# A change to a kernel

A Trainium2 kernel in Tile for eight cores. Each change is traced through the code before it is run; then its result is given, and at the end why.

## The inputs

From the reference program:

~~~python
D_MODEL = 1024
BATCH = 1
SEQ = 256
DEPTH = 2
HEAD_DIM = 64
EPS = 1e-6
A_HEADS = 4
A_PATTERNS = ((128, 1), (512, 4), (2048, 16))
A_BLOCK = 128
ROPE_THETA = 500000.0
ROPE_DIM = HEAD_DIM // 4
R_HEADS = 4
R_QK_DIM = 64
R_V_DIM = 128
R_CHUNK = 128
R_ROPE_THETA = 10000.0
S_CHANNELS = 256
S_GROUP = 16
S_GROUPS = S_CHANNELS // S_GROUP
S_STATE = 64
A_WIDTH = A_HEADS * HEAD_DIM
R_WIDTH = R_HEADS * R_V_DIM
MIX_WIDTH = A_WIDTH + R_WIDTH + S_CHANNELS
IN_SPLITS = (A_WIDTH, A_WIDTH, A_WIDTH, R_HEADS * R_QK_DIM, R_HEADS * R_QK_DIM, R_WIDTH, R_WIDTH, S_CHANNELS)
IN_COLS = sum(IN_SPLITS)
D_FF = 2816
N_EXPERTS = 8
TOP_K = 2
D_FF_EXPERT = 3584
kernel_name = "hybrid_dilated_retention_s5_moe_block"
_drawn_inputs = setup_float32
def setup_float32(seed: int = 0) -> dict:
    key = jax.random.key(0)
    ks = iter(jax.random.split(key, 32))
    f32 = jnp.float32
    L = DEPTH
    NE = (DEPTH + 1) // 2
    NO = DEPTH // 2
    G, P = S_GROUPS, S_STATE
    def nrm(shape, scale):
        return jax.random.normal(next(ks), shape, f32) * scale
    return {
        "x": nrm((BATCH, SEQ, D_MODEL), 1.0),
        "norm1_g": 1.0 + nrm((L, D_MODEL), 0.02),
        "w_in": nrm((L, D_MODEL, IN_COLS), D_MODEL ** -0.5),
        "q_norm_g": 1.0 + nrm((L, HEAD_DIM), 0.02),
        "k_norm_g": 1.0 + nrm((L, HEAD_DIM), 0.02),
        "ret_gn_g": 1.0 + nrm((L, R_WIDTH), 0.02),
        "ssm_a_re": -0.5 + nrm((L, G, P), 0.01),
        "ssm_a_im": jnp.pi * jnp.arange(P, dtype=f32)[None, None, :] + nrm((L, G, P), 0.01),
        "ssm_b_re": nrm((L, G, P, S_GROUP), (2 * S_GROUP) ** -0.5),
        "ssm_b_im": nrm((L, G, P, S_GROUP), (2 * S_GROUP) ** -0.5),
        "ssm_c_re": nrm((L, G, S_GROUP, P), 0.5),
        "ssm_c_im": nrm((L, G, S_GROUP, P), 0.5),
        "ssm_d": nrm((L, S_CHANNELS), 0.5),
        "ssm_log_dt": jax.random.uniform(next(ks), (L, G), f32, math.log(1e-3), math.log(1e-1)),
        "ssm_glu_w": nrm((L, S_CHANNELS, S_CHANNELS), S_CHANNELS ** -0.5),
        "ssm_glu_b": nrm((L, S_CHANNELS), 0.01),
        "w_out": nrm((L, MIX_WIDTH, D_MODEL), MIX_WIDTH ** -0.5),
        "norm2_g": 1.0 + nrm((L, D_MODEL), 0.02),
        "ffn_w_gate": nrm((NE, D_MODEL, D_FF), D_MODEL ** -0.5),
        "ffn_w_up": nrm((NE, D_MODEL, D_FF), D_MODEL ** -0.5),
        "ffn_w_down": nrm((NE, D_FF, D_MODEL), D_FF ** -0.5),
        "moe_router": nrm((NO, D_MODEL, N_EXPERTS), D_MODEL ** -0.5),
        "moe_w_gate": nrm((NO, N_EXPERTS, D_MODEL, D_FF_EXPERT), D_MODEL ** -0.5),
        "moe_w_up": nrm((NO, N_EXPERTS, D_MODEL, D_FF_EXPERT), D_MODEL ** -0.5),
        "moe_w_down": nrm((NO, N_EXPERTS, D_FF_EXPERT, D_MODEL), D_FF_EXPERT ** -0.5),
    }
def setup_float32(seed=0):
    import zlib
    import numpy as np
    out = dict(_drawn_inputs(seed))
    spreads = {}
    factors = {'q_norm_g': 8.0, 'k_norm_g': 8.0, 'ssm_a_re': 39.228, 'ssm_glu_b': 22.123}
    for name, (base, spread) in spreads.items():
        noise = np.random.default_rng([zlib.crc32(name.encode()), seed]).standard_normal(out[name].shape)
        drawn = base * np.exp(spread * noise) if base else spread * noise
        out[name] = jnp.asarray(drawn.astype(out[name].dtype))
    for name, factor in factors.items():
        out[name] = (out[name] * factor).astype(out[name].dtype)
    return out
def setup_inputs():
    return {k: jnp.asarray(v).astype(jnp.bfloat16) for k, v in setup_float32(0).items()}
~~~

## The kernel

This version passes the check below. Parts that the changes do not touch are left out, as marked.

~~~python
import ml_dtypes
import numpy as np
import concourse.bass as bass
from concourse import mybir
BF = mybir.dt.bfloat16
HF = mybir.dt.float16
F32 = mybir.dt.float32
AF = mybir.ActivationFunctionType
OP = mybir.AluOpType
AXX = mybir.AxisListType.X
CORES = ("core_a", "core_b", "hbm")
GROUPS = [list(range(8))]
EPS = 1e-6
NEG = -1e30
W_EARLY = 480 + 256 + 256
W_LATE = 64 + 2
SLOT = 8192
def input_shard_spec():
    return {
        "ssm_a_re": (None, CORES, None),
        "ssm_a_im": (None, CORES, None),
        "ssm_b_re": (None, CORES, None, None),
# ... lines 23 to 35 left out
def rope_table(theta, rot):
    half = rot // 2
    inv = np.power(np.float32(theta), -np.arange(half, dtype=np.float32) * np.float32(2.0) / np.float32(rot))
    ang = np.arange(256, dtype=np.float32)[:, None] * inv[None, :].astype(np.float32)
    c, s = np.cos(ang.astype(np.float64)), np.sin(ang.astype(np.float64))
    return np.concatenate([c, c], 1), np.concatenate([-s, s], 1)
# ... lines 42 to 50 left out
    early = np.zeros((8, 128, W_EARLY), np.float32)
    late = np.zeros((128, W_LATE), np.float32)
# ... lines 53 to 71 left out
def kernel(tc, ins, outs):
    nc = tc.nc
    V, S, G, T = nc.vector, nc.scalar, nc.gpsimd, nc.tensor
    pid = nc.partition_id()
# ... lines 76 to 80 left out
    d_late = nc.inline_tensor(l_np, name="tab_late")
    d_rank = nc.inline_tensor(u_np, name="tab_rank")
    d_time = nc.inline_tensor(t_np, name="tab_time")
    d_eye = nc.inline_tensor(np.eye(128, dtype=np.float32), name="tab_eye")
    SYNC = mybir.DependencyInfo(mybir.DependencyClass.Sync, mybir.DependencyReason.DATA)
    big_cm = tc.sbuf_pool(name="big", bufs=1)
    persist_cm = tc.sbuf_pool(name="persist", bufs=1)
    psum_mm_cm = tc.tile_pool(name="psmm", bufs=4, space=bass.MemoryType.PSUM)
    psum_tp_cm = tc.tile_pool(name="pstp", bufs=2, space=bass.MemoryType.PSUM)
    psum_ac_cm = tc.tile_pool(name="psac", bufs=2, space=bass.MemoryType.PSUM)
    big = big_cm.__enter__()
    persist = persist_cm.__enter__()
    psmm = psum_mm_cm.__enter__()
    pstp = psum_tp_cm.__enter__()
    psac = psum_ac_cm.__enter__()
    def mm_tile(name):
        return psmm.tile([128, 512], F32, name=name, tag="mm")
    def ac_tile(name):
        return psac.tile([128, 512], F32, name=name, tag="ac")
    def at(shape, dt, name, off):
        return big.tile(shape, dt, name=name, tag=name, offset=off)
    h_mine = persist.tile([128, 256], F32, name="h_mine")
    identb = persist.tile([128, 128], BF, name="identb")
    identh = persist.tile([128, 128], HF, name="identh")
    identf = persist.tile([128, 128], F32, name="identf")
    onesf = persist.tile([128, 128], F32, name="onesf")
    gT = persist.tile([128, 40], F32, name="gT")
    gmine = persist.tile([128, 4], F32, name="gmine")
    wr = persist.tile([128, 8], BF, name="wr")
    wrg = persist.tile([128, 8], F32, name="wrg")
    late = persist.tile([128, W_LATE], F32, name="late")
    iot = persist.tile([128, 256], BF, name="iot")
    uxb = persist.tile([128, 2, 256], BF, name="uxb")
    early_cm = tc.sbuf_pool(name="early", bufs=1)
    early = early_cm.__enter__()
    wk_cm = tc.sbuf_pool(name="work", bufs=1)
    wk = wk_cm.__enter__()
    def wt(shape, dt, name, bufs=1):
        return wk.tile(shape, dt, name=name, tag=name, bufs=bufs)
    WIN = 14 * SLOT
    FFO = WIN + 9728
    SECT = [("U", 0, [(2304, 32, pid)]), ("K", 512, [(256, 64, head), (1024, 64, head)]),
# ... lines 123 to 125 left out
    def bulk(dst, src_, throttle=True):
        i = nc.sync.dma_start(out=dst, in_=src_)
        if throttle:
            if len(chain) >= 3:
                tc.add_manual_dep(i.ins, chain[-3].ins.name, SYNC, reason="bulk loads leave the queue to exchanges")
            chain.append(i)
    def load_win(l, before_gate=None):
        wv = ins["w_in"][l].rearrange("(k p) c -> p k c", p=128)
        w = {}
        for nm, off, parts in SECT:
            if nm == "G" and before_gate is not None:
                before_gate()
            wid = sum(p[1] for p in parts)
            w[nm] = at([128, 8, wid], BF, f"win{l}{nm}", WIN + off)
            d = 0
            for base, n, idx in parts:
                bulk(w[nm][:, :, d:d + n], wv[:, :, bass.ds(idx * n + base, n)], l == 1)
                d += n
        return w
    zt = wk.tile([128, 512], BF, name="zt", tag="zh")
    V.memset(zt[:], 0.0)
    one1 = early.tile([128, 1], F32, name="one1")
    V.memset(one1[:], 0.0)
    x_sb = at([128, 2, 1024], BF, "x_sb", 12 * SLOT)
    nc.sync.dma_start(out=x_sb[:], in_=ins["x"][0].rearrange("(t p) d -> p t d", p=128))
    nc.scalar.dma_start(out=identf[:], in_=d_eye[:, :])
    dum0 = early.tile([128, 1], F32, name="dum0")
    with tc.manual_schedule(engines={mybir.EngineType.Activation}):
        S.activation(dum0[:], one1[:], AF.Exp)
    rows = early.tile([20, 128], BF, name="rows")
    rows2 = early.tile([20, 128], BF, name="rows2")
    nc.sync.dma_start(out=rows[0:16, :], in_=ins["norm1_g"][:, :].rearrange("l (k p) -> (l k) p", p=128))
    nc.sync.dma_start(out=rows[16:18, :], in_=ins["ssm_a_re"][:, :, :].rearrange("l g p -> l (g p)"))
    nc.sync.dma_start(out=rows[18:20, :], in_=ins["ssm_a_im"][:, :, :].rearrange("l g p -> l (g p)"))
    ldt = early.tile([128, 2], BF, name="ldt")
    with nc.allow_non_contiguous_dma(reason="per-state parameters"):
        for g in range(2):
            nc.scalar.dma_start(out=ldt[64 * g:64 * g + 64, :],
                                in_=ins["ssm_log_dt"][:, g].partition_broadcast(64))
    ttab = at([128, 256], F32, "ttab", 11 * SLOT)
    nc.scalar.dma_start(out=ttab[:], in_=d_time[:, :])
    tab = early.tile([128, W_EARLY], F32, name="tab")
    def load_tab():
        nc.sync.dma_start(out=tab[:], in_=d_early[bass.ds(pid * 128, 128), :])
    win = [load_win(0, load_tab), None]
    bri = early.tile([128, 2, 2, 16], BF, name="bri")
    nc.sync.dma_start(out=bri[:, :, 0, :], in_=ins["ssm_b_re"][:, :, :, :].rearrange("l g p c -> (g p) l c"))
    nc.sync.dma_start(out=bri[:, :, 1, :], in_=ins["ssm_b_im"][:, :, :, :].rearrange("l g p c -> (g p) l c"))
    cbd = early.tile([32, 2, 2, 128], BF, name="cbd")
    V.memset(cbd[:], 0.0)
    for g in range(2):
        for ri, nm in enumerate(("ssm_c_re", "ssm_c_im")):
            nc.sync.dma_start(out=cbd[16 * g:16 * g + 16, :, ri, 64 * g:64 * g + 64],
                              in_=ins[nm][:, g].rearrange("l c p -> c l p"))
    gq = early.tile([128, 2, 2, 64], BF, name="gq")
    nc.sync.dma_start(out=gq[:, :, 0, :], in_=ins["q_norm_g"][:, :].partition_broadcast(128))
    nc.sync.dma_start(out=gq[:, :, 1, :], in_=ins["k_norm_g"][:, :].partition_broadcast(128))
    nc.sync.dma_start(out=rows2[0:16, :], in_=ins["norm2_g"][:, :].rearrange("l (k p) -> (l k) p", p=128))
    nc.sync.dma_start(out=rows2[16:20, :], in_=ins["ssm_glu_b"][:, :].rearrange("l (k p) -> (l k) p", p=128))
    gng = early.tile([128, 2, 128], BF, name="gng")
    nc.sync.dma_start(out=gng[:], in_=ins["ret_gn_g"][:, bass.ds(head * 128, 128)].partition_broadcast(128))
    dsk = early.tile([128, 2, 32], BF, name="dsk")
    nc.sync.dma_start(out=dsk[:], in_=ins["ssm_d"][:, :].partition_broadcast(128))
    gluw = early.tile([128, 2, 2, 256], BF, name="gluw")
    wo = early.tile([128, 2, 8, 128], BF, name="wo")
    def load_out(l):
        bulk(gluw[:, l], ins["ssm_glu_w"][l].rearrange("(k p) c -> p k c", p=128))
        bulk(wo[:, l], ins["w_out"][l].rearrange("(k p) c -> p k c", p=128))
    load_out(0)
    fg = at([128, 8, 352], BF, "fg", FFO)
    fu = at([128, 8, 352], BF, "fu", FFO + 5632)
    fd = at([128, 3, 1024], BF, "fd", FFO + 11264)
    fact = at([128, 3, 256], HF, "fact", FFO + 17408)
    for kh in range(2):
        ks = slice(4 * kh, 4 * kh + 4)
        bulk(fg[:, ks], ins["ffn_w_gate"][0].rearrange("(k p) c -> p k c", p=128)[:, ks])
        bulk(fu[:, ks], ins["ffn_w_up"][0].rearrange("(k p) c -> p k c", p=128)[:, ks])
    bulk(fd[:, 0:2, :], ins["ffn_w_down"][0, 0:256].rearrange("(k p) c -> p k c", p=128))
    bulk(fd[0:96, 2, :], ins["ffn_w_down"][0, 256:352])
    gv = ins["moe_w_gate"][0, 0].rearrange("(k p) f -> p k f", p=128)
    uv = ins["moe_w_up"][0, 0].rearrange("(k p) f -> p k f", p=128)
    dv = ins["moe_w_down"][0, 0].rearrange("(k p) d -> p k d", p=128)
    def load_gu(nm, view, q, slot):
        t = at([128, 8, 512], BF, f"{nm}{q}", slot * SLOT)
        for kh in range(4):
            bulk(t[:, 2 * kh:2 * kh + 2, :], view[:, 2 * kh:2 * kh + 2, 512 * q:512 * q + 512])
        return t
    def load_d(q, slot):
        t = at([128, 4, 1024], BF, f"d{q}", slot * SLOT)
        for kh in range(4):
            bulk(t[:, kh, :], dv[:, 4 * q + kh, :])
        return t
    V.memset(onesf[:], 1.0)
    mhalf = persist.tile([128, 4], F32, name="mhalf")
    V.memset(mhalf[:], -0.5)
    bbd = early.tile([128, 2, 2, 32], HF, name="bbd")
    V.memset(bbd[:], 0.0)
    BT = early.tile([32, 2, 2, 128], HF, name="BT")
    CT = early.tile([128, 2, 3, 32], HF, name="CT")
    def warm(src_, count):
        n = min(512, src_.shape[-1])
        dps = psac.tile([128, 512], F32, name="warm", tag="ac")
        for _ in range(count):
            T.matmul(dps[:, 0:n], lhsT=src_[:, 0:128], rhs=src_[:, 0:n], start=True, stop=True)
    def rsqrt(dst, src_, eps):
        n = src_.shape[1]
        t = wt([128, n], F32, f"rs_t{n}", 2)
        V.tensor_scalar(out=t[:], in0=src_, scalar1=eps, scalar2=None, op0=OP.add)
        G.tensor_tensor(out=dst, in0=t[:], in1=mhalf[:, 0:n], op=OP.pow)
    def prep_b(l):
        p1 = wt([128, 2, 16], F32, "bbp", 2)
        V.tensor_scalar(out=p1[:, 0, :], in0=bri[:, l, 1, :], scalar1=fim[:, l:l + 1], scalar2=None, op0=OP.mult)
        V.tensor_scalar(out=p1[:, 1, :], in0=bri[:, l, 0, :], scalar1=fim[:, l:l + 1], scalar2=None, op0=OP.mult)
        for g in range(2):
            r = slice(64 * g, 64 * g + 64)
            c = slice(16 * g, 16 * g + 16)
            V.scalar_tensor_tensor(out=bbd[r, l, 0, c], in0=bri[r, l, 0, :], scalar=fre[r, l:l + 1], in1=p1[r, 0, :],
                                   op0=OP.mult, op1=OP.subtract)
            V.scalar_tensor_tensor(out=bbd[r, l, 1, c], in0=bri[r, l, 1, :], scalar=fre[r, l:l + 1], in1=p1[r, 1, :],
                                   op0=OP.mult, op1=OP.add)
        pb = pstp.tile([32, 2, 128], HF, name="pb", tag="tp")
        pc = pstp.tile([128, 2, 32], BF, name="pc", tag="tp")
        for ri in range(2):
            T.transpose(pc[:, ri, :], cbd[:, l, ri, :], identb[0:32, 0:32])
        for ri in range(2):
            T.transpose(pb[:, ri, :], bbd[:, l, ri, :], identh[:])
        return pb, pc
    def prep_c(l, pb, pc):
        V.tensor_copy(BT[:, l], pb[:])
        V.tensor_copy(CT[:, l, 0, :], pc[:, 0, :])
        V.tensor_scalar(out=CT[:, l, 1:3, :], in0=pc[:], scalar1=-1.0, scalar2=None, op0=OP.mult)
    TWO_PI = 6.2831845
    MAGIC = 12582912.0
    sp = {}
    def st(name, shape=(128, 2)):
        sp[name] = early.tile(list(shape), F32, name="s_" + name)
        return sp[name]
    def vtt(o, a, b_, op):
        V.tensor_tensor(out=o, in0=a, in1=b_, op=op)
    def gtt(o, a, b_, op):
        G.tensor_tensor(out=o, in0=a, in1=b_, op=op)
    scn = [0]
    def scr(shape, name, off):
        scn[0] += 1
        return at(shape, F32, f"{name}{scn[0]}", 11 * SLOT + off)
    def frac(dst, src_):
        n = src_.shape[1]
        t = wt([128, n], F32, "frac_t") if n < 16 else scr([128, n], "frac_w", 1024)
        V.tensor_scalar(out=t[:], in0=src_, scalar1=MAGIC, scalar2=MAGIC, op0=OP.add, op1=OP.subtract)
        vtt(dst, src_, t[:], OP.subtract)
    cosT = early.tile([128, 2, 256], F32, name="cosT")
    sinT = early.tile([128, 2, 256], F32, name="sinT")
    def trig(l):
        ang = scr([128, 256], "ang", 2048 + 3072 * l)
        fr = scr([128, 256], "angf", 3072 + 3072 * l)
        V.tensor_scalar(out=ang[:], in0=ttab[:], scalar1=phi[:, l:l + 1], scalar2=None, op0=OP.mult)
        frac(fr[:], ang[:])
        S.activation(sinT[:, l, :], fr[:], AF.Sin, scale=TWO_PI)
        fr2 = scr([128, 256], "angg", 4096 + 3072 * l)
        V.tensor_scalar(out=ang[:], in0=ang[:], scalar1=0.25, scalar2=None, op0=OP.add)
        frac(fr2[:], ang[:])
        S.activation(cosT[:, l, :], fr2[:], AF.Sin, scale=TWO_PI)
# ... lines 288 to 295 left out
    def xtr(k2):
        pst = psmm.tile([128, 2, 256], BF, name="xtp", tag="mm")
        for kk in range(2):
            for b in range(2):
                k = 2 * k2 + kk
                T.transpose(pst[:, kk, 128 * b:128 * b + 128], x_sb[:, b, 128 * k:128 * k + 128], identb[:])
        xps.append(pst)
    xtr(0)
    pt = pstp.tile([128, 20], BF, name="pt", tag="tp")
# ... lines 305 to 318 left out
    def hi(k):
        S.activation(xhi[k][:], xps[k // 2][:, k % 2, :], AF.Copy, scale=gT[:, k:k + 1])
    def rem(k):
        V.scalar_tensor_tensor(out=xlo[k][:], in0=xps[k // 2][:, k % 2, :], scalar=gT[:, k:k + 1], in1=xhi[k][:],
                               op0=OP.mult, op1=OP.subtract)
# ... lines 324 to 334 left out
    V.tensor_scalar(out=th[:], in0=th[:], scalar1=1.0 / (2.0 * np.pi), scalar2=None, op0=OP.mult)
# ... lines 336 to 346 left out
    ssq0 = early.tile([128, 2], F32, name="ssq0")
    junk = at([128, 1024], BF, "junk", 12 * SLOT + 4096)
    for b in range(2):
        S.activation(junk[:], x_sb[:, b, :], AF.Square, scale=1.0 / 32.0, accum_out=ssq0[:, b:b + 1])
    warm(zt, 4)
    r0 = early.tile([128, 2], F32, name="r0")
    trig(0)
    rsqrt(r0[:], ssq0[:], EPS)
    S.activation(dum0[:], one1[:], AF.Tanh)
    prw = st("prw", (128, 4))
    def prep_f(l):
        c, s_, m_ = cosT[:, l, 1:2], sinT[:, l, 1:2], mag[:, l:l + 1]
        q = slice(l, l + 1)
        V.tensor_scalar(out=prw[:, 0:1], in0=c, scalar1=m_, scalar2=-1.0, op0=OP.mult, op1=OP.add)
        vtt(prw[:, 1:2], s_, m_, OP.mult)
        vtt(prw[:, 2:3], prw[:, 1:2], aii[:, q], OP.mult)
        vtt(prw[:, 3:4], prw[:, 0:1], aii[:, q], OP.mult)
        V.scalar_tensor_tensor(out=fre[:, q], in0=prw[:, 0:1], scalar=ari[:, q], in1=prw[:, 2:3], op0=OP.mult, op1=OP.add)
        V.scalar_tensor_tensor(out=fim[:, q], in0=prw[:, 1:2], scalar=ari[:, q], in1=prw[:, 3:4], op0=OP.mult, op1=OP.subtract)
    gtab = early.tile([128, 2, 3, 64], F32, name="gtab")
    gngh = early.tile([128, 2, 128], F32, name="gngh")
    dskf = early.tile([128, 2, 32], F32, name="dskf")
    glubh = early.tile([128, 4], F32, name="glubh")
    def prep_g(l):
        G.tensor_scalar(out=gtab[:, l, 0, :], in0=gq[:, l, 0, :], scalar1=0.125, scalar2=None, op0=OP.mult)
        for sg in (1, 2):
            G.tensor_copy(gtab[:, l, sg, :], gq[:, l, 1, :])
    def prep_m(l):
        G.tensor_scalar(out=gngh[:, l], in0=gng[:, l], scalar1=0.5, scalar2=None, op0=OP.mult)
        G.tensor_copy(dskf[:, l], dsk[:, l])
    def gather(dst, src_, pattern="R p f -> S p R f", **kw):
        with tc.collective(replica_groups=GROUPS, shared_outs=[dst], sems=1) as cc:
            (recv,) = cc.sems
            cc.remote_dma_broadcast_einops(dst, src_, remote_sem=recv, **({"rearrange": pattern} if kw.get("a2a") else {"repeat": pattern}))
            cc.wait_inc(recv, 16, acquire=[dst])
    last_pay = [None]
    def send_h(gcol, name, pool=None, router=None):
        pl = wk if pool is None else pool
        nx = 2 if router is None else 18
        wid = 256 + 2 * nx
        pay = wt([128, 292], HF, "hpay")
        sq = wt([128, 256], F32, "hsq")
        S.activation(sq[:], h_mine[:], AF.Square, scale=1.0 / 32.0)
        V.tensor_scalar(out=pay[:, 0:256], in0=h_mine[:], scalar1=gmine[:, gcol:gcol + 1], scalar2=None, op0=OP.mult)
        ps = psac.tile([128, nx], F32, name="ssqp", tag="ac")
        for b in range(2):
            if router is not None:
                T.matmul(ps[:, 2 + 8 * b:10 + 8 * b], lhsT=h_mine[:, 128 * b:128 * b + 128], rhs=router[:], start=True, stop=True)
        for b in range(2):
            T.matmul(ps[:, b:b + 1], lhsT=sq[:, 128 * b:128 * b + 128], rhs=onesf[:, 0:1], start=True, stop=True)
        sums = pay[:, 256:wid].bitcast(BF)
        V.tensor_copy(sums[:, 0:nx], ps[:])
        last_pay[0] = V.tensor_tensor(out=sums[:, nx:2 * nx], in0=ps[:], in1=sums[:, 0:nx], op=OP.subtract)
        recv = at([128, 8, wid], HF, name, 18 * SLOT) if pool is None else pool.tile([128, 8, wid], HF, name=name)
        gather(recv[:], pay[:, 0:wid])
        warm(pay[:, 0:256], 18)
        ssq = pl.tile([128, nx], F32, name=f"ssq{nx}", tag=f"ssq{nx}")
        V.tensor_reduce(out=ssq[:], in_=recv[:, :, 256:wid].bitcast(BF).rearrange("p s (h b) -> p b s h", h=2), axis=mybir.AxisListType.XY, op=OP.add)
        r = pl.tile([128, 2], F32, name="rstd", tag="rstd")
        rsqrt(r[:], ssq[:, 0:2], EPS)
        if router is not None:
            return recv, r, ssq
        return recv, r
    def mixers(l, xs, rstd, lo):
        w = win[l]
        if l == 0:
            region = region0
        else:
            region = tc.manual_schedule(engines={mybir.EngineType.PE, mybir.EngineType.DVE, mybir.EngineType.Activation})
            region.__enter__()
        rq3 = wt([128, 3], F32, "rq3")
        V.tensor_copy(rq3[:, 0:1], rstd[:, bass.ds(half, 1)])
        V.tensor_copy(rq3[:, 1:3], rstd[:])
        r8 = wt([128, 3], F32, "r8")
        V.tensor_scalar(out=r8[:], in0=rq3[:], scalar1=0.125, scalar2=None, op0=OP.mult)
        def proj(dst, sect, tok, last=True, first=True):
            for k in range(8):
                T.matmul(dst, lhsT=(xs[k][:, tok] if isinstance(xs, list) else xs[:, k, tok]), rhs=w[sect][:, k, :],
                         start=(first and k == 0), stop=(last and k == 7))
        blk = [slice(0, 128), slice(128, 256)]
        mine = bass.ds(half * 128, 128)
        PU = mm_tile("PU")
        for b in range(2):
            proj(PU[:, 32 * b:32 * b + 32], "U", blk[b])
        US = wt([128, 2, 32], HF, "US")
        for b in range(2):
            V.tensor_scalar(out=US[:, b, :], in0=PU[:, 32 * b:32 * b + 32], scalar1=rstd[:, b:b + 1], scalar2=None, op0=OP.mult)
        PK = mm_tile("PK")
        def proj_lo(dst, sect, tok, last=False):
            for k in range(8):
                T.matmul(dst, lhsT=lo[k][:, tok], rhs=w[sect][:, k, 0:64], start=False, stop=(last and k == 7))
        pu = pstp.tile([32, 256], HF, name="pu", tag="tp")
        uT = wt([32, 256], HF, "uT")
        def utr():
            for b in range(2):
                T.transpose(pu[:, 128 * b:128 * b + 128], US[:, b, :], identh[:])
            S.copy(uT[:], pu[:])
        proj(PK[:, 128:256], "K", blk[0], False)
        proj(PK[:, 256:384], "K", blk[1], False, False)
# ... lines 446 to 453 left out
        QK = wt([128, 3, 128], F32, "QK")
# ... lines 455 to 457 left out
        X = mm_tile("X")
        Xv = X[:].rearrange("p (r t) -> p r t", r=2)
        cb = cosT[:, l:l + 1, :].to_broadcast([128, 2, 256])
        sb = sinT[:, l:l + 1, :].to_broadcast([128, 2, 256])
        def xmm():
            for ri in range(2):
                T.matmul(X[:, 256 * ri:256 * ri + 256], lhsT=BT[:, l, ri, :], rhs=uT[:], start=True, stop=True)
        PV = mm_tile("PV")
# ... lines 466 to 469 left out
        QR = wt([128, 3, 128], F32, "QR")
# ... lines 471 to 503 left out
        PG = ac_tile("PG")
        proj(PG[:, 0:128], "G", mine)
        pq = pstp.tile([128, 3, 128], F32, name="pq", tag="tp")
        for sg in range(3):
            T.transpose(pq[:, sg, :], QR[:, sg, :], identf[:])
        QT = wt([128, 3, 128], F32, "QT")
# ... lines 510 to 513 left out
        VA = wt([128, 2, 192], HF, "VA")
# ... lines 515 to 525 left out
        gs = wk.tile([128, 2, 256], F32, name="gs", tag="xb")
# ... lines 527 to 530 left out
        SR = mm_tile("SR")
        SA = mm_tile("SA")
# ... lines 533 to 540 left out
        OR = ac_tile("OR")
# ... lines 542 to 544 left out
        V.tensor_reduce(out=nm[:], in_=sc[:], axis=AXX, op=OP.max, negate=True)
# ... lines 546 to 549 left out
        V.bn_stats(out=bs[:], in_=OR[:, 0:128])
        mv = wt([128, 2], F32, "mv")
        V.bn_aggr(out=mv[:], in_=bs[:])
# ... lines 553 to 556 left out
        Y = mm_tile("Yssm")
# ... lines 558 to 562 left out
        pp = pstp.tile([128, 2, 128], HF, name="pp", tag="tp")
        for b in range(2):
            T.transpose(pp[:, b, :], pe[:, 128 * b:128 * b + 128], identh[:])
        peT = wt([128, 2, 128], HF, "peT")
        S.copy(peT[:], pp[:])
        yn = wt([128, 128], F32, "yn")
        yr = wt([128, 128], HF, "yr")
        py = pstp.tile([128, 128], HF, name="py", tag="tp")
        y = wt([128, 64], F32, "ys")
        y2 = wt([128, 64], F32, "ys2")
        ty = wt([128, 64], F32, "tys")
        V.scalar_tensor_tensor(out=y[:], in0=Y[:, 0:64], scalar=1.0 / 16.0, in1=sk[:].rearrange("p b c -> p (b c)"),
                               op0=OP.mult, op1=OP.add)
        V.tensor_scalar(out=yn[:], in0=OR[:, 0:128], scalar1=mv[:, 0:1], scalar2=rg[:], op0=OP.subtract, op1=OP.mult)
# ... lines 577 to 579 left out
        V.tensor_scalar(out=y2[:], in0=y2[:], scalar1=0.044715, scalar2=1.0, op0=OP.mult, op1=OP.add)
        V.reciprocal(ls[:], ls[:])
        vtt(y2[:], y2[:], y[:], OP.mult)
        S.activation(ty[:], y2[:], AF.Tanh, scale=float(np.sqrt(2.0 / np.pi)))
        S.copy(pay[:, 0:128], py[:])
        V.tensor_scalar(out=y[:], in0=y[:], scalar1=0.5, scalar2=None, op0=OP.mult)
        OA = mm_tile("OA")
        for b in range(2):
            T.matmul(OA[:, 0:64], lhsT=peT[:, b, :], rhs=VA[:, b, 0:64], start=(b == 0), stop=(b == 1))
        V.tensor_scalar(out=pay[:, 128:192], in0=OA[:, 0:64], scalar1=ls[:], scalar2=None, op0=OP.mult)
        V.scalar_tensor_tensor(out=pay[:, 192:256], in0=ty[:], scalar=1.0, in1=y[:], op0=OP.add, op1=OP.mult)
        if l == 0:
            pxm = pstp.tile([128, 2, 128], BF, name="pxm", tag="tp")
            for b in range(2):
                T.transpose(pxm[:, b, :], x_sb[:, b, bass.ds(pid * 128, 128)], identb[:])
            V.tensor_copy(h_mine[:], pxm[:].rearrange("p b t -> p (b t)"))
            pt2 = pstp.tile([128, 20], BF, name="pt2", tag="tp")
            T.transpose(pt2[:], rows2[:], identb[0:20, 0:20])
            V.tensor_copy(gT[:, 16:36], pt2[:])
            for n in range(4):
                V.tensor_copy(gmine[:, n:n + 1], gT[:, bass.ds(pid + 8 * n, 1)])
            V.tensor_scalar(out=glubh[:], in0=gT[:, 32:36], scalar1=0.5, scalar2=None, op0=OP.mult)
        if l == 0:
            trig(1)
            S.activation(dum0[:], one1[:], AF.Tanh)
            prep_f(1)
            prep_c(1, *prep_b(1))
            prep_g(1)
            prep_m(1)
        region.__exit__(None, None, None)
        R = at([128, 8, 256], HF, f"mrecv{l}", 18 * SLOT)
        gather(R[:], pay[:])
        warm(pay, 18)
        pz = pstp.tile([128, 2, 2, 128], HF, name="pz", tag="tp")
        pa = pstp.tile([128, 2, 2, 128], HF, name="pa", tag="tp")
        zc = wt([128, 2, 256], HF, "zc")
        ac = wt([128, 2, 256], HF, "ac_")
        for b in range(2):
            V.tensor_copy(zc[:, b, :].rearrange("p (s c) -> p s c", s=8), R[:, :, 192 + 32 * b:224 + 32 * b])
            S.copy(ac[:, b, :].rearrange("p (s c) -> p s c", s=4), R[:].rearrange("p (s b) c -> p s b c", b=2)[:, :, b, 128:192])
        for m in range(2):
            for b in range(2):
# ... lines 622 to 627 left out
        aT = wt([128, 2, 256], HF, "aT")
        S.copy(aT[:], pa[:].rearrange("p m b t -> p m (b t)"))
        GL = mm_tile("GL")
        for m in range(2):
            for k in range(2):
                T.matmul(GL[:, 256 * m:256 * m + 256], lhsT=gluw[:, l, k, 128 * m:128 * m + 128], rhs=zT[:, k, :],
                         start=(k == 0), stop=(k == 1))
        tgl = wk.tile([128, 2, 256], F32, name="tgl", tag="xa")
        for m in range(2):
            S.activation(tgl[:, m, :], GL[:, 256 * m:256 * m + 256], AF.Tanh, scale=0.5, bias=glubh[:, 2 * l + m:2 * l + m + 1])
        yc = wt([128, 2, 256], HF, "yc")
        zh = wt([128, 2, 256], HF, "zh")
        V.tensor_scalar(out=zh[:], in0=zT[:], scalar1=0.5, scalar2=None, op0=OP.mult)
        for m in range(2):
            V.scalar_tensor_tensor(out=yc[:, m], in0=tgl[:, m], scalar=1.0, in1=zh[:, m], op0=OP.add, op1=OP.mult)
        HO = ac_tile("HO")
        for hh in range(4):
            T.matmul(HO[:, 0:256], lhsT=wo[:, l, 2 + hh, :], rhs=R[:, 2 * hh:2 * hh + 2, 0:128], start=(hh == 0), stop=False)
        for m in range(2):
            T.matmul(HO[:, 0:256], lhsT=wo[:, l, m, :], rhs=aT[:, m, :], start=False, stop=False)
        for m in range(2):
            T.matmul(HO[:, 0:256], lhsT=wo[:, l, 6 + m, :], rhs=yc[:, m, :], start=False, stop=(m == 1))
        vtt(h_mine[:], h_mine[:], HO[:, 0:256], OP.add)
    def ffn():
        R, r = send_h(2, "hr_f")
        rb = wk.tile([128, 256], F32, name="rb", tag="hsq")
        with tc.manual_schedule(engines={mybir.EngineType.PE}):
            dg = wk.tile([128, 2, 128], F32, name="dg", tag="sc")
            for b in range(2):
                V.tensor_scalar(out=dg[:, b, :], in0=identf[:], scalar1=r[:, b:b + 1], scalar2=None, op0=OP.mult)
            GUS = []
            for f in range(3):
                n = 96 if f == 2 else 128
                GU = mm_tile("GU")
                GUS.append(GU)
                for wi, wm in enumerate((fg, fu)):
                    for k in range(8):
                        T.matmul(GU[0:n, 256 * wi:256 * wi + 256], lhsT=wm[:, k, 128 * f:128 * f + n], rhs=R[:, k, 0:256],
                                 start=(k == 0), stop=(k == 7))
                if f == 0:
                    RB = ac_tile("RB")
                    for b in range(2):
                        T.matmul(RB[:, 128 * b:128 * b + 128], lhsT=onesf[:], rhs=dg[:, b, :], start=True, stop=True)
                    V.tensor_copy(rb[:], RB[:, 0:256])
        for f in range(3):
            n = 96 if f == 2 else 128
            GU = GUS[f]
            a = wk.tile([128, 2, 256], F32, name="fa", tag=("xa", "xb")[f % 2])
            vtt(a[0:n], GU[0:n].rearrange("p (w t) -> p w t", w=2), rb[0:n].unsqueeze(1).to_broadcast([n, 2, 256]), OP.mult)
            tz = at([128, 256], F32, f"ftz{f}", FFO + 18944 + 1024 * (f % 2))
            S.activation(tz[0:n], a[0:n, 0, :], AF.Tanh, scale=0.5)
            V.scalar_tensor_tensor(out=tz[0:n], in0=tz[0:n], scalar=1.0, in1=a[0:n, 0, :], op0=OP.add, op1=OP.mult)
            V.scalar_tensor_tensor(out=fact[0:n, f, :], in0=tz[0:n], scalar=0.5, in1=a[0:n, 1, :], op0=OP.mult, op1=OP.mult)
        snd = at([128, 8, 256], HF, "fsnd", 12 * SLOT)
        Ds = [mm_tile("D") for _ in range(4)]
        for f in range(3):
            n = 96 if f == 2 else 128
            for m in range(8):
                T.matmul(Ds[m // 2][:, 256 * (m % 2):256 * (m % 2) + 256], lhsT=fd[0:n, f, 128 * m:128 * m + 128], rhs=fact[0:n, f, :],
                         start=(f == 0 and m % 2 == 0), stop=(f == 2 and m % 2 == 1))
        for m2 in range(4):
            (S.copy if m2 % 2 else V.tensor_copy)(snd[:, 2 * m2:2 * m2 + 2, :], Ds[m2][:].rearrange("p (m t) -> p m t", m=2))
        rc = at([128, 8, 256], HF, "frcv", 12 * SLOT + 4096)
        gather(rc[:], snd[:], "R p S f -> S p R f", a2a=True)
        warm(snd[:, 7, :], 18)
        A = ac_tile("Fsum")
        for s_ in range(8):
            T.matmul(A[:, 0:256], lhsT=identh[:], rhs=rc[:, s_, :], start=(s_ == 0), stop=(s_ == 7))
        vtt(h_mine[:], h_mine[:], A[:, 0:256], OP.add)
    wg, wu, wd = [None] * 7, [None] * 7, [None] * 7
    mixers(0, xhi, r0, xlo)
    bulk(wr[:], ins["moe_router"][0][bass.ds(pid * 128, 128), :])
    bulk(late[:], d_late[:, :])
    bulk(uxb[:], d_rank[0:256, :].rearrange("(b p) t -> p b t", p=128))
    bulk(iot[:], d_rank[256:384, :])
    for q in range(6):
        wg[q] = load_gu("g", gv, q, 2 * q)
        if q == 1:
            win[1] = load_win(1)
            load_out(1)
        wu[q] = load_gu("u", uv, q, 2 * q + 1)
    ffn()
    wg[6] = load_gu("g", gv, 6, 12)
    wu[6] = load_gu("u", uv, 6, 13)
    wd[2] = load_d(2, 16)
    wd[3] = load_d(3, 17)
    R1, r1 = send_h(1, "hr_1")
    mixers(1, R1[:, :, 0:256], r1, None)
    wd[0] = load_d(0, 14)
    wd[1] = load_d(1, 15)
    V.tensor_scalar(out=wrg[:], in0=wr[:], scalar1=gmine[:, 3:4], scalar2=None, op0=OP.mult)
    R2p, r2, lgs = send_h(3, "hr_2", persist, router=wrg)
    GUT = [mm_tile(f"MGU{i}") for i in range(4)]
    with tc.issue_after(last_pay[0].ins):
        for g_ in GUT:
            V.memset(g_[:], 0.0)
    r2p = r2
# ... lines 725 to 727 left out
    with tc.sbuf_pool(name="moe", bufs=1, reuse_waits="tile") as mo:
        wd[4] = mo.tile([128, 4, 1024], BF, name="d4")
        for kh in range(2):
            bulk(wd[4][:, 2 * kh:2 * kh + 2, :], dv[:, 16 + 2 * kh:18 + 2 * kh, :])
        htok = mo.tile([128, 2, 1024], BF, name="htok", tag="htok")
        rreg = tc.manual_schedule(engines={mybir.EngineType.PE, mybir.EngineType.DVE})
        rreg.__enter__()
        for b in range(2):
            for kh in range(2):
                ph = pstp.tile([128, 512], HF, name="ph", tag="tp")
                for kk in range(4):
                    T.transpose(ph[:, 128 * kk:128 * kk + 128], R2p[:, 4 * kh + kk, 128 * b:128 * b + 128], identh[:])
                S.activation(htok[:, b, 512 * kh:512 * kh + 512], ph[:], AF.Copy, scale=r2p[:, b:b + 1])
            warm(R2p[:, b, 0:256], 6 if b == 0 else 3)
        lg = mo.tile([128, 2, 8], F32, name="lg")
        c1 = mo.tile([128, 2, 8, 8], F32, name="c1")
        c2 = mo.tile([128, 2, 8, 8], F32, name="c2")
        tri = late[:, 0:64].rearrange("p (e j) -> p e j", e=8)
        for b in range(2):
            ljb = lu[:, b, :].unsqueeze(1).to_broadcast([128, 8, 8])
# ... lines 748 to 752 left out
        rank = mo.tile([128, 2, 8], F32, name="rank")
        V.tensor_reduce(out=rank[:], in_=c1[:], axis=AXX, op=OP.add)
        selb = mo.tile([128, 2, 8], BF, name="selb")
        V.tensor_scalar(out=selb[:], in0=rank[:], scalar1=1.5, scalar2=None, op0=OP.is_lt)
        selm = mo.tile([128, 2], BF, name="selm")
        V.tensor_copy(selm[:].unsqueeze(2), selb[:, :, bass.ds(pid, 1)])
        onesb = mo.tile([128, 1], BF, name="onesb")
        V.memset(onesb[:], 1.0)
        PX = psac.tile([128, 2], F32, name="PX", tag="ac")
# ... lines 762 to 764 left out
        CN = psac.tile([1, 1], F32, name="CN", tag="ac")
        for b in range(2):
            T.matmul(CN[:], lhsT=selm[:, b:b + 1], rhs=onesb[:], start=(b == 0), stop=(b == 1))
        px = mo.tile([128, 2], F32, name="px")
        V.tensor_copy(px[:], PX[:])
        cnt = mo.tile([1, 1], mybir.dt.int32, name="cnt")
        V.tensor_scalar(out=cnt[:], in0=CN[:], scalar1=1.0, scalar2=None, op0=OP.max)
# ... lines 772 to 775 left out
        gm = mo.tile([128, 2, 256], BF, name="gm")
        for b in range(2):
            V.tensor_scalar(out=gm[:, b, :], in0=iot[:], scalar1=px[:, b:b + 1], scalar2=None, op0=OP.is_equal)
        def dyn(ap):
            return ap.shape_from_register(sreg)
        rreg.__exit__(None, None, None)
        for b in range(2):
            V.tensor_scalar(out=lg[:, b, :], in0=lu[:, b, :], scalar1=r2p[:, b:b + 1], scalar2=None, op0=OP.mult)
        m1 = mo.tile([128, 2], F32, name="m1")
        V.tensor_reduce(out=m1[:], in_=lg[:], axis=AXX, op=OP.max)
        ex = mo.tile([128, 2, 8], F32, name="ex")
        vtt(ex[:], lg[:], m1[:].unsqueeze(2).to_broadcast([128, 2, 8]), OP.subtract)
        S.activation(ex[:], ex[:], AF.Exp)
        dum = mo.tile([128, 2], F32, name="dum")
        S.activation(dum[:], ex[:, :, 0], AF.Silu)
        xg = mo.tile([128, 8, 256], BF, name="xg", tag="xg")
# ... lines 792 to 798 left out
        oneh = mo.tile([128, 8, 2, 256], BF, name="oneh")
        sbc = mo.tile([128, 2, 8, 128], BF, name="sbc", tag="htok")
        for b in range(2):
            G.tensor_copy(sbc[:, b], selb[:, b, :].unsqueeze(2).to_broadcast([128, 8, 128]))
        def onehot(e):
            PR = psac.tile([128, 256], F32, name="PR", tag="ac")
            for b in range(2):
                T.matmul(PR[:], lhsT=sbc[:, b, e, :], rhs=uxb[:, b, :], start=(b == 0), stop=(b == 1))
            prb = mo.tile([128, 256], BF, name="prb", tag="prb", bufs=2)
            S.copy(prb[:], PR[:])
            for sb in range(2):
                V.tensor_scalar(out=oneh[:, e, sb, :], in0=prb[:], scalar1=late[:, 64 + sb:65 + sb], scalar2=None, op0=OP.is_equal)
        gc = mo.tile([128, 2], F32, name="gc")
        def gates():
            vtt(ex[:], ex[:], selb[:], OP.mult)
            dn = mo.tile([128, 2], F32, name="dn")
# ... lines 815 to 817 left out
            gate_m = mo.tile([128, 2], F32, name="gate_m")
            V.tensor_copy(gate_m[:].unsqueeze(2), ex[:, :, bass.ds(pid, 1)])
            gh = mo.tile([128, 2, 2], BF, name="gh")
            V.tensor_copy(gh[:, 0, :], gate_m[:])
            vtt(gh[:, 1, :], gate_m[:], gh[:, 0, :], OP.subtract)
            GC = psac.tile([128, 2], F32, name="GC", tag="ac")
            for sb in range(2):
                for n, (b, hl) in enumerate(((0, 0), (1, 0), (0, 1), (1, 1))):
                    T.matmul(GC[:, sb:sb + 1], lhsT=gm[:, b, 128 * sb:128 * sb + 128], rhs=gh[:, hl, b:b + 1], start=(n == 0), stop=(n == 3))
            V.tensor_copy(gc[:], GC[:])
        act = mo.tile([128, 28, 256], BF, name="act")
        for q in range(7):
            for f4 in range(4):
                f = 4 * q + f4
                GU = GUT[f % 4]
                for wi, wm in enumerate((wg[q], wu[q])):
                    for k in range(8):
                        T.matmul(dyn(GU[:, 256 * wi:256 * wi + 256]), lhsT=wm[:, k, 128 * f4:128 * f4 + 128], rhs=dyn(xg[:, k, :]),
                                 start=(k == 0), stop=(k == 7))
                sg = mo.tile([128, 256], F32, name="sg", tag="sg", bufs=2)
                S.activation(sg[:], GU[:, 0:256], AF.Silu)
                vtt(act[:, f, :], sg[:], GU[:, 256:512], OP.mult)
                if f == 5:
                    gates()
            if q < 2:
                wd[5 + q] = load_d(5 + q, q)
        ys = mo.tile([128, 8, 2, 128], BF, name="ysnd")
        def finish(m, yT):
            pyt = pstp.tile([128, 2, 128], BF, name="pyt", tag="tp")
            for sb in range(2):
                T.transpose(pyt[:, sb, :], yT[:, 128 * sb:128 * sb + 128], identb[:])
            for sb in range(2):
                V.tensor_scalar(out=ys[:, m, sb, :], in0=pyt[:, sb, :], scalar1=gc[:, sb:sb + 1], scalar2=None, op0=OP.mult)
        prev = None
        for m in range(8):
            YD = GUT[m % 4]
            for f in range(28):
                T.matmul(dyn(YD[:, 0:256]), lhsT=wd[f // 4][:, f % 4, 128 * m:128 * m + 128], rhs=dyn(act[:, f, :]),
                         start=(f == 0), stop=(f == 27))
            yT = mo.tile([128, 256], BF, name="yT", tag="yT", bufs=2)
            S.copy(yT[:], YD[:, 0:256])
            if prev is not None:
                finish(*prev)
            prev = (m, yT)
        finish(*prev)
        for e in range(8):
            onehot(e)
        yr_ = mo.tile([128, 8, 256], BF, name="yrcv", tag="xg")
        gather(yr_[:], ys[:].rearrange("p s b d -> p s (b d)"), "R p S f -> S p R f", a2a=True)
        fr = mo.tile([128, 2, 8, 128], BF, name="fr", tag="htok")
        ov = out[0].rearrange("(b p) (r d) -> b p r d", p=128, r=8)
        for b in range(2):
            fo = mo.tile([128, 128], BF, name=f"fo{b}")
            FO = ac_tile("FO")
            T.matmul(FO[:, 0:128], lhsT=h_mine[:, 128 * b:128 * b + 128], rhs=identf[:], start=True, stop=False)
            for e in range(8):
                for sb in range(2):
                    T.matmul(FO[:, 0:128], lhsT=oneh[:, e, sb, 128 * b:128 * b + 128], rhs=yr_[:, e, 128 * sb:128 * sb + 128],
                             start=False, stop=(e == 7 and sb == 1))
            V.tensor_copy(fo[:], FO[:, 0:128])
            gather(fr[:, b], fo[:])
            (nc.sync if b else nc.scalar).dma_start(out=ov[b], in_=fr[:, b])
    for cm in (psum_ac_cm, psum_tp_cm, psum_mm_cm, persist_cm, big_cm):
        cm.__exit__(None, None, None)
~~~

## The check

Each version is built for the chip and then run in the instruction-level simulator with its race detector on. The run must end, and the outputs must be finite and agree with the reference within bounds. A version can fail by a data race, a semaphore race, a deadlock, NaN or inf, wrong values, a read of memory that it has not written, or a refusal by the build. The simulator fills memory that was never written with NaN and refuses most reads of bytes that still belong to an earlier tile. Tile gives a tile its slot at its first write; tiles of one tag take their slots in the order in which the code first writes them, while other ready work may be reordered; a deadlock over slots is found when the kernel is built. The race detector takes semaphore waits and drains, with what follows from them, as order. Queue order serves between TensorE's matmuls and transposes, except in the row-tile case below; on another engine it does not order a compute instruction's write after an earlier compute instruction's read, whatever the distance. It also counts as data races, when nothing orders them, two engines on one PSUM bank and 32-partition quadrant, reads included; two matmuls from different row tiles of one tiling mode into one bank and quadrant; and two Pool instructions in which different Q7 cores both read or both write the same 16 partitions, the cores being counted from each operand's start partition. A wait on an engine's compute instruction covers its earlier compute instructions. Most reads of SBUF or PSUM bytes last written under another tensor's name are refused, padding included.

## Change 1, to the kernel above

~~~diff
--- before.py
+++ after.py
@@ -171,35 +171,41 @@
     bri = early.tile([128, 2, 2, 16], BF, name="bri")
     nc.sync.dma_start(out=bri[:, :, 0, :], in_=ins["ssm_b_re"][:, :, :, :].rearrange("l g p c -> (g p) l c"))
     nc.sync.dma_start(out=bri[:, :, 1, :], in_=ins["ssm_b_im"][:, :, :, :].rearrange("l g p c -> (g p) l c"))
+    gq = early.tile([128, 2, 2, 64], BF, name="gq")
+    nc.sync.dma_start(out=gq[:, :, 0, :], in_=ins["q_norm_g"][:, :].partition_broadcast(128))
+    nc.sync.dma_start(out=gq[:, :, 1, :], in_=ins["k_norm_g"][:, :].partition_broadcast(128))
+    gluw = early.tile([128, 2, 2, 256], BF, name="gluw")
+    wo = early.tile([128, 2, 8, 128], BF, name="wo")
+    def load_out(l):
+        bulk(gluw[:, l], ins["ssm_glu_w"][l].rearrange("(k p) c -> p k c", p=128), l == 1)
+        bulk(wo[:, l], ins["w_out"][l].rearrange("(k p) c -> p k c", p=128), l == 1)
     cbd = early.tile([32, 2, 2, 128], BF, name="cbd")
     V.memset(cbd[:], 0.0)
     for g in range(2):
         for ri, nm in enumerate(("ssm_c_re", "ssm_c_im")):
             nc.sync.dma_start(out=cbd[16 * g:16 * g + 16, :, ri, 64 * g:64 * g + 64],
                               in_=ins[nm][:, g].rearrange("l c p -> c l p"))
-    gq = early.tile([128, 2, 2, 64], BF, name="gq")
-    nc.sync.dma_start(out=gq[:, :, 0, :], in_=ins["q_norm_g"][:, :].partition_broadcast(128))
-    nc.sync.dma_start(out=gq[:, :, 1, :], in_=ins["k_norm_g"][:, :].partition_broadcast(128))
+    load_out(0)
+    fg = at([128, 8, 352], BF, "fg", FFO)
+    fu = at([128, 8, 352], BF, "fu", FFO + 5632)
+    fd = at([128, 3, 1024], BF, "fd", FFO + 11264)
+    fact = at([128, 3, 256], HF, "fact", FFO + 17408)
+    def load_gu_ffn(kh):
+        ks = slice(4 * kh, 4 * kh + 4)
+        bulk(fg[:, ks], ins["ffn_w_gate"][0].rearrange("(k p) c -> p k c", p=128)[:, ks], False)
+        bulk(fu[:, ks], ins["ffn_w_up"][0].rearrange("(k p) c -> p k c", p=128)[:, ks], False)
     nc.sync.dma_start(out=rows2[0:16, :], in_=ins["norm2_g"][:, :].rearrange("l (k p) -> (l k) p", p=128))
     nc.sync.dma_start(out=rows2[16:20, :], in_=ins["ssm_glu_b"][:, :].rearrange("l (k p) -> (l k) p", p=128))
     gng = early.tile([128, 2, 128], BF, name="gng")
     nc.sync.dma_start(out=gng[:], in_=ins["ret_gn_g"][:, bass.ds(head * 128, 128)].partition_broadcast(128))
     dsk = early.tile([128, 2, 32], BF, name="dsk")
     nc.sync.dma_start(out=dsk[:], in_=ins["ssm_d"][:, :].partition_broadcast(128))
-    gluw = early.tile([128, 2, 2, 256], BF, name="gluw")
-    wo = early.tile([128, 2, 8, 128], BF, name="wo")
-    def load_out(l):
-        bulk(gluw[:, l], ins["ssm_glu_w"][l].rearrange("(k p) c -> p k c", p=128))
-        bulk(wo[:, l], ins["w_out"][l].rearrange("(k p) c -> p k c", p=128))
-    load_out(0)
-    fg = at([128, 8, 352], BF, "fg", FFO)
-    fu = at([128, 8, 352], BF, "fu", FFO + 5632)
-    fd = at([128, 3, 1024], BF, "fd", FFO + 11264)
-    fact = at([128, 3, 256], HF, "fact", FFO + 17408)
-    for kh in range(2):
-        ks = slice(4 * kh, 4 * kh + 4)
-        bulk(fg[:, ks], ins["ffn_w_gate"][0].rearrange("(k p) c -> p k c", p=128)[:, ks])
-        bulk(fu[:, ks], ins["ffn_w_up"][0].rearrange("(k p) c -> p k c", p=128)[:, ks])
+    load_gu_ffn(0)
+    nc.sync.dma_start(out=wr[:], in_=ins["moe_router"][0][bass.ds(pid * 128, 128), :])
+    nc.sync.dma_start(out=late[:], in_=d_late[:, :])
+    nc.sync.dma_start(out=uxb[:], in_=d_rank[0:256, :].rearrange("(b p) t -> p b t", p=128))
+    nc.sync.dma_start(out=iot[:], in_=d_rank[256:384, :])
+    load_gu_ffn(1)
     bulk(fd[:, 0:2, :], ins["ffn_w_down"][0, 0:256].rearrange("(k p) c -> p k c", p=128))
     bulk(fd[0:96, 2, :], ins["ffn_w_down"][0, 256:352])
     gv = ins["moe_w_gate"][0, 0].rearrange("(k p) f -> p k f", p=128)
@@ -380,7 +386,7 @@
             cc.remote_dma_broadcast_einops(dst, src_, remote_sem=recv, **({"rearrange": pattern} if kw.get("a2a") else {"repeat": pattern}))
             cc.wait_inc(recv, 16, acquire=[dst])
     last_pay = [None]
-    def send_h(gcol, name, pool=None, router=None):
+    def send_h(gcol, name, pool=None, router=None, meanwhile=None):
         pl = wk if pool is None else pool
         nx = 2 if router is None else 18
         wid = 256 + 2 * nx
@@ -400,6 +406,9 @@
         recv = at([128, 8, wid], HF, name, 18 * SLOT) if pool is None else pool.tile([128, 8, wid], HF, name=name)
         gather(recv[:], pay[:, 0:wid])
         warm(pay[:, 0:256], 18)
+        if meanwhile is not None:
+            with tc.issue_after(last_pay[0].ins):
+                meanwhile()
         ssq = pl.tile([128, nx], F32, name=f"ssq{nx}", tag=f"ssq{nx}")
         V.tensor_reduce(out=ssq[:], in_=recv[:, :, 256:wid].bitcast(BF).rearrange("p s (h b) -> p b s h", h=2), axis=mybir.AxisListType.XY, op=OP.add)
         r = pl.tile([128, 2], F32, name="rstd", tag="rstd")
@@ -599,13 +608,6 @@
             for n in range(4):
                 V.tensor_copy(gmine[:, n:n + 1], gT[:, bass.ds(pid + 8 * n, 1)])
             V.tensor_scalar(out=glubh[:], in0=gT[:, 32:36], scalar1=0.5, scalar2=None, op0=OP.mult)
-        if l == 0:
-            trig(1)
-            S.activation(dum0[:], one1[:], AF.Tanh)
-            prep_f(1)
-            prep_c(1, *prep_b(1))
-            prep_g(1)
-            prep_m(1)
         region.__exit__(None, None, None)
         R = at([128, 8, 256], HF, f"mrecv{l}", 18 * SLOT)
         gather(R[:], pay[:])
@@ -649,7 +651,10 @@
             T.matmul(HO[:, 0:256], lhsT=wo[:, l, 6 + m, :], rhs=yc[:, m, :], start=False, stop=(m == 1))
         vtt(h_mine[:], h_mine[:], HO[:, 0:256], OP.add)
     def ffn():
-        R, r = send_h(2, "hr_f")
+        def trig1():
+            trig(1)
+            S.activation(dum0[:], one1[:], AF.Tanh)
+        R, r = send_h(2, "hr_f", meanwhile=trig1)
         rb = wk.tile([128, 256], F32, name="rb", tag="hsq")
         with tc.manual_schedule(engines={mybir.EngineType.PE}):
             dg = wk.tile([128, 2, 128], F32, name="dg", tag="sc")
@@ -690,16 +695,16 @@
         rc = at([128, 8, 256], HF, "frcv", 12 * SLOT + 4096)
         gather(rc[:], snd[:], "R p S f -> S p R f", a2a=True)
         warm(snd[:, 7, :], 18)
+        prep_f(1)
+        prep_c(1, *prep_b(1))
+        prep_g(1)
+        prep_m(1)
         A = ac_tile("Fsum")
         for s_ in range(8):
             T.matmul(A[:, 0:256], lhsT=identh[:], rhs=rc[:, s_, :], start=(s_ == 0), stop=(s_ == 7))
         vtt(h_mine[:], h_mine[:], A[:, 0:256], OP.add)
     wg, wu, wd = [None] * 7, [None] * 7, [None] * 7
     mixers(0, xhi, r0, xlo)
-    bulk(wr[:], ins["moe_router"][0][bass.ds(pid * 128, 128), :])
-    bulk(late[:], d_late[:, :])
-    bulk(uxb[:], d_rank[0:256, :].rearrange("(b p) t -> p b t", p=128))
-    bulk(iot[:], d_rank[256:384, :])
     for q in range(6):
         wg[q] = load_gu("g", gv, q, 2 * q)
         if q == 1:
@@ -842,30 +847,42 @@
             if q < 2:
                 wd[5 + q] = load_d(5 + q, q)
         ys = mo.tile([128, 8, 2, 128], BF, name="ysnd")
-        def finish(m, yT):
-            pyt = pstp.tile([128, 2, 128], BF, name="pyt", tag="tp")
+        def down(f, m, first, last):
+            T.matmul(dyn(GUT[m // 2][:, 256 * (m % 2):256 * (m % 2) + 256]), lhsT=wd[f // 4][:, f % 4, 128 * m:128 * m + 128],
+                     rhs=dyn(act[:, f, :]), start=first and m % 2 == 0, stop=last and m % 2 == 1)
+        for n, q in enumerate((2, 3, 0, 1, 4, 5)):
+            for f4 in range(4):
+                for m in range(8):
+                    down(4 * q + f4, m, n == 0 and f4 == 0, False)
+            for e in ((), (0, 1), (2, 3), (4, 5), (6,), (7,))[n]:
+                onehot(e)
+        yTs = []
+        def finish(j):
+            pyt = pstp.tile([128, 2, 2, 128], BF, name="pyt", tag="tp")
+            for mm in range(2):
+                for sb in range(2):
+                    T.transpose(pyt[:, sb, mm, :], yTs[j][:, mm, 128 * sb:128 * sb + 128], identb[:])
             for sb in range(2):
-                T.transpose(pyt[:, sb, :], yT[:, 128 * sb:128 * sb + 128], identb[:])
-            for sb in range(2):
-                V.tensor_scalar(out=ys[:, m, sb, :], in0=pyt[:, sb, :], scalar1=gc[:, sb:sb + 1], scalar2=None, op0=OP.mult)
-        prev = None
-        for m in range(8):
-            YD = GUT[m % 4]
-            for f in range(28):
-                T.matmul(dyn(YD[:, 0:256]), lhsT=wd[f // 4][:, f % 4, 128 * m:128 * m + 128], rhs=dyn(act[:, f, :]),
-                         start=(f == 0), stop=(f == 27))
-            yT = mo.tile([128, 256], BF, name="yT", tag="yT", bufs=2)
-            S.copy(yT[:], YD[:, 0:256])
-            if prev is not None:
-                finish(*prev)
-            prev = (m, yT)
-        finish(*prev)
-        for e in range(8):
-            onehot(e)
+                if sb:
+                    S.activation(ys[:, 2 * j:2 * j + 2, sb, :], pyt[:, sb], AF.Copy, scale=gc[:, sb:sb + 1])
+                else:
+                    V.tensor_scalar(out=ys[:, 2 * j:2 * j + 2, sb, :], in0=pyt[:, sb], scalar1=gc[:, sb:sb + 1], scalar2=None, op0=OP.mult)
+        for j in range(4):
+            for m in (2 * j, 2 * j + 1):
+                for f4 in range(4):
+                    down(24 + f4, m, False, f4 == 3)
+            yT = mo.tile([128, 2, 256], BF, name="yT", tag="yT", bufs=2)
+            yTs.append(yT)
+            (V.tensor_copy if j % 2 else S.copy)(yT[:], GUT[j][:].rearrange("p (m t) -> p m t", m=2))
+            if j:
+                finish(j - 1)
+        finish(3)
         yr_ = mo.tile([128, 8, 256], BF, name="yrcv", tag="xg")
         gather(yr_[:], ys[:].rearrange("p s b d -> p s (b d)"), "R p S f -> S p R f", a2a=True)
+        warm(ys[:, 7].rearrange("p b d -> p (b d)"), 18)
         fr = mo.tile([128, 2, 8, 128], BF, name="fr", tag="htok")
         ov = out[0].rearrange("(b p) (r d) -> b p r d", p=128, r=8)
+        fos = []
         for b in range(2):
             fo = mo.tile([128, 128], BF, name=f"fo{b}")
             FO = ac_tile("FO")
@@ -874,8 +891,14 @@
                 for sb in range(2):
                     T.matmul(FO[:, 0:128], lhsT=oneh[:, e, sb, 128 * b:128 * b + 128], rhs=yr_[:, e, 128 * sb:128 * sb + 128],
                              start=False, stop=(e == 7 and sb == 1))
-            V.tensor_copy(fo[:], FO[:, 0:128])
-            gather(fr[:, b], fo[:])
+            (S.copy if b else V.tensor_copy)(fo[:], FO[:, 0:128])
+            fos.append(fo)
+        with tc.collective(replica_groups=GROUPS, shared_outs=[fr[:, 0], fr[:, 1]], sems=2) as cc:
+            for b in range(2):
+                cc.remote_dma_broadcast_einops(fr[:, b], fos[b][:], remote_sem=cc.sems[b], repeat="R p f -> S p R f")
+            for b in range(2):
+                cc.wait_inc(cc.sems[b], 16, acquire=[fr[:, b]])
+        for b in range(2):
             (nc.sync if b else nc.scalar).dma_start(out=ov[b], in_=fr[:, b])
     for cm in (psum_ac_cm, psum_tp_cm, psum_mm_cm, persist_cm, big_cm):
         cm.__exit__(None, None, None)
~~~

### Trace

1. The hunks, in order.
- Setup: `gq`, `gluw`, `wo`, `load_out(0)` move earlier. `gluw`, `wo`, `fg`, `fu` lose the throttle for layer 0. `wr`, `late`, `uxb`, `iot` load here on the SP queue.
- `send_h` gains `meanwhile`, run inside `tc.issue_after(last_pay[0].ins)`.
- `mixers` loses `trig(1)`, the Tanh, `prep_f/b/c/g/m(1)`.
- `ffn` runs `trig(1)` during its first exchange and the preps during its second.
- MoE down projection: `GUT[m // 2]` holds two m halves per bank, with `onehot` in between; `yT` becomes [128,2,256] and `pyt` [128,2,2,128]. ACT shares the scaling.
- Tail: a `warm`, then one collective with two semaphores in place of two gathers.

2. Early loads. `wr`, `late`, `uxb`, `iot` are persist tiles declared before these lines, and `d_late`, `d_rank` are made at the top. Each is a whole-tile DMA, and their readers come in the MoE part. `load_out` is defined after both its tiles. `bulk(..., l == 1)` with l=0 neither waits nor appends to `chain`; the first throttled entries are now `fd`, where `len(chain) >= 3` guards the index. This closes.

3. `trig(1)` after the move. It reads `ttab`, 1024 bytes at 11*SLOT, and writes scratch in slot 11: `ang` at 5120, `frac_w` at 1024, `angf` at 6144, `angg` at 7168. Between `mixers(0)` and `ffn()` the loop runs q=0 (slots 0,1), q=3 (6,7), q=5 (10,11). Thus `wu[5] = load_gu("u", uv, 5, 11)` takes 8*512*2 = 8192 bytes, all of slot 11, and is traced before `ttab`'s last read. Does it overwrite `ttab`, or close a cycle?

4. A tile gets its bytes at its first write, and a release depends on all accessors of the tile. `ttab`'s release therefore includes the `ang` multiply of `trig(1)`, and u5's first DMA must stay behind it. `ang` needs 5120..6144, which layer 0's scratch does not use. u5 has its own tag, and ready work may pass it.

5. A cycle needs `trig(1)` to want something from u5. It waits for `last_pay`, which needs `h_mine` from `mixers(0)`, where no u5 is read. On the load side, win1 and `load_out(1)` are queued at q=1, ahead of u5 in `chain`; g6 and later loads follow `ffn`. Nothing before `trig(1)` waits for u5.

6. Can u5 slip in halfway? `ttab` is free after the first multiply, but `ang` lives until `vtt(dst, src_, ...)` of the second `frac`, which itself writes `angg`. `angg` lives until the cosine Sin. So u5 follows the whole of `trig(1)`. If the builder instead forced overlapping fixed-offset tiles into code order, `ang` would wait for u5, u5 for `ttab` and `ttab` for `ang`: a deadlock. The printed lines do not show that rule for different tags, so this stays the main risk.

7. Layer-1 preps. `prep_f(1)` reads `cosT[:, 1]`, `sinT[:, 1]`, written by `trig(1)` earlier in `ffn`. `prep_b` takes two "tp" tiles of two slots, and `prep_c` reads both; no other "tp" tile is open there. `gtab`, `gngh`, `BT`, `CT` of layer 1 are first read in `mixers(1)`, after these writes. The operands stay in SBUF for the Pool ops `prep_g` and `prep_m`.

8. Accumulation in `down`. First trip f=8: m=0 has start=True and clears the bits of bank 0; m=1 has start=False onto columns 256.. with bits clear, so it overwrites. Per the Trainium skill's PSUM page, `first_mm` clears the whole 2 KiB bank over the quadrants written, and later groups with disjoint columns may then start without it. m=6,7 do the same in `GUT[3]`. A middle trip, f=0 at n=2, has both flags false and adds. The last, f4=3 with m=2j+1, has stop=True. The order q=2,3,0,1,4,5 then 24..27 covers 28 tiles once each. No second start hits an open bank.

9. Register-sized columns. `yT` copies all 512 columns, although each half is written only up to the count. The rest was zeroed by `V.memset(g_[:], 0.0)`. `gc` is zero for unused slots, since the `gm` columns past the count match no token (the rank lines are partly left out). Finite times zero is harmless.

10. `yT` has two slots: j=2 needs yT0 free, and `finish(0)` is issued at j=1. `pyt` is 2*2*128*2 = 1024 bytes, within a bank. DVE and ACT both read `pyt`; the skill's PSUM page calls that a collision if simultaneous, but Tile serialises two engines on a bank within a tensor. ACT takes a [128,1] SBUF scale and PSUM input, both legal. The same tracking covers `GUT[j]`, where `down` waits for the `sg`/`vtt` reads.

11. `onehot`: e runs 0..7 once. PR uses "ac" with two slots, freed by `S.copy(prb...)`; FO and `warm` follow. `sbc` precedes `fr` in tag "htok", and its last read is `onehot(7)`. The order is kept.

12. Space: `yT` adds 1024 bytes. big 18*8192+4160 = 151616; the printed moe tiles come to about 51200 with padding; persist about 9472. The sum is about 212288, against about 212,800. About 500 bytes remain; small tiles on left-out lines could use some, so the total cannot be made exact.

13. Final collective: each `fr[:, b]` has its own semaphore, and `wait_inc(cc.sems[b], 16, ...)` waits for it before the `ov[b]` store. The sources `fos[0]`, `fos[1]` are separate tiles written before the sends. No increment of one semaphore can serve the other wait.

14. Weighing: no certain fault is met. The riskiest new access is the late read of `ttab` under u5's slot, closed by the release depending on all accessors and by `ang` being free to go first. A slot deadlock there ranks next, then the tight space. The forecast is a pass, with real doubt about slot 11.

Verdict before the run: it passes the check (chance of passing: 57 in 100).

### Result

The version deadlocked.

~~~text
concourse.bass_interp.DeadlockException: Deadlock detected!
Tile u5_747 (needed by I-748, InstDMACopy from kernel.py::127) is waiting for a slot of tag 'u5' (without tag= or offset=, a tile's tag is its name) of pool 'big' (bufs=1); live tiles on the bytes of that tag's free slots: ttab_154.
Tile mrecv1_1242 (needed by I-1243, InstRemoteDMABroadcastHostgenTriggerAnt from kernel.py::384) is waiting for a slot of tag 'mrecv1' (without tag= or offset=, a tile's tag is its name) of pool 'big' (bufs=1); live tiles on the bytes of that tag's free slots: hr_1_1008.
If tiles on the same bytes must be live at the same time, give one of them other bytes, for example with offset= or a larger ring window.
Core 0, ins I-751, InstDMACopy from kernel.py::127 deadlocked waiting for instruction I-748, InstDMACopy from kernel.py::127 to complete in instruction I-751
Core 0, ins I-787, InstTensorScalarPtr from kernel.py::287 deadlocked waiting for instruction I-748, InstDMACopy from kernel.py::127 to start in instruction I-787
Core 0, ins I-789, InstTensorScalarPtr from kernel.py::280 deadlocked waiting for instruction I-787, InstTensorScalarPtr from kernel.py::287 to complete in instruction I-789
Core 0, ins I-789, InstTensorScalarPtr from kernel.py::280 deadlocked waiting for instruction I-748, InstDMACopy from kernel.py::127 to start in instruction I-789
Core 0, ins I-790, InstTensorTensor from kernel.py::270 deadlocked waiting for instruction I-789, InstTensorScalarPtr from kernel.py::280 to complete in instruction I-790
Core 0, ins I-790, InstTensorTensor from kernel.py::270 deadlocked waiting for instruction I-787, InstTensorScalarPtr from kernel.py::287 to complete in instruction I-790
Core 0, ins I-790, InstTensorTensor from kernel.py::270 deadlocked waiting for instruction I-748, InstDMACopy from kernel.py::127 to start in instruction I-790
[cut]
~~~

## Trying a fix

Step 6 named this deadlock. `u5_747` (I-748) waits for `ttab_154`, whose last reader I-787, the `ang` multiply, waits for I-748 to start. Overlapping offset tiles keep program order of first writes, so `trig(1)` must be traced before `u5`. Moving only that load keeps the new overlap.

~~~diff
--- before.py
+++ after.py
@@ -711,6 +711,8 @@
             win[1] = load_win(1)
             load_out(1)
-        wu[q] = load_gu("u", uv, q, 2 * q + 1)
+        if q < 5:
+            wu[q] = load_gu("u", uv, q, 2 * q + 1)
     ffn()
+    wu[5] = load_gu("u", uv, 5, 11)
     wg[6] = load_gu("g", gv, 6, 12)
     wu[6] = load_gu("u", uv, 6, 13)
~~~

With `u5` traced after `ffn()`, all first writes of `trig(1)` in slot 11 precede it, and `u5` waits for their uses. `mrecv1` behind `hr_1` looks like a consequence: layer 1 needs the preps that need `sinT` and `cosT`. The load adds no bytes and its readers are in the MoE part. Remaining risks are the roughly 500 bytes of SBUF left and a fault in the new tail or down projection; a pass is likelier. Chance of passing: 77 in 100.

The patched version passed the check.

The patched version passed, which bears out the slot-order cause; it was not run on a chip. The patch cures the cycle and keeps `trig(1)` inside the first exchange of `ffn()`. It gives up only the place of `u5` ahead of `ffn()` in the code, and `u5` had to follow `trig(1)` in any case. That `mrecv1` was a consequence fits the pass. No other printed place needs mending.

## Why change 1 failed

The rule that decides the case is settled from the tools' source: tiles placed by offset that overlap keep the program order of their first writes, whatever their tags, and each first write waits for the last use of the earlier tiles on its bytes. Before the change `trig(1)` stood in `mixers(0)`, ahead of every `load_gu`, so its reads and scratch in slot 11 came before `u5`.

On a chip. The build stops while the instructions are being ordered, so no program exists and nothing reaches a chip.

The trace in hindsight. Step 6 went wrong. Step 3 had the right overlap and step 6 even wrote the cycle out, then kept it only as a risk: "The printed lines do not show that rule for different tags". Step 4's "ready work may pass it" assumed that `ang` could take bytes ahead of `u5` because its tag differs. The code gave a warning: both go through `big.tile(..., offset=off)` with offsets in slot 11, all of which `u5` takes, so the bytes are shared. Step 5 looked only for data that `trig(1)` takes from `u5`, not for its scratch's bytes. Step 6's "So u5 follows the whole of `trig(1)`" is false for the same reason: `ang`, `frac_w1`-style scratch and the other tiles that `trig(1)` writes in slot 11 have to wait for the last use of `u5`. Step 14's "`ang` being free to go first" repeats the error, and its "no certain fault is met" falls with it.

Step 8's "No second start hits an open bank" and step 13 stand as far as the passing run shows, except that in step 13 it is the store reading `fr[:, b]` that waits, since `wait_inc` here only declares the count. Step 12's total stays approximate; the patched version builds, so space was not the fault.

To carry over. When a computation is moved past a load whose tile shares fixed-offset bytes with the computation's inputs and scratch, list the first writes on those bytes in code order. If an input was first written on those bytes before the load, and a read of it after the load writes or needs scratch that is first written on those bytes after the load, the order deadlocks even under different tags.
